# A change to a kernel

A Trainium2 kernel in raw Bass. Each change is traced through the code before it is run; then its result is given, and at the end why.

## The inputs

From the reference program:

~~~python
D_MODEL = 1024
BATCH = 1
SEQ = 256
DEPTH = 4
N_MIXERS = 3
EPS = 1e-6
SB_HEAD_DIM = 64
SB_HEADS = D_MODEL // SB_HEAD_DIM
Q_BLOCK = 128
CHUNK = 128
SG_WIDTH = D_MODEL
SG_GROUPS = 8
SG_HEAD_DIM = SG_WIDTH // SG_GROUPS
SSM_GROUP = 16
SSM_GROUPS = D_MODEL // SSM_GROUP
SSM_STATE = 64
DT_MIN = 1e-3
DT_MAX = 1e-1
D_FF = 2816
CONV_K = 3
N_A = (DEPTH + 2) // 3
N_B = (DEPTH + 1) // 3
N_C = DEPTH // 3
DEPTH_2 = 1
HEAD_DIM = 64
ROPE_DIM = HEAD_DIM // 4
ROPE_THETA = 500000.0
NORM_EPS = 1e-6
ATTN_SCALE = HEAD_DIM ** -0.5
NSA_HEADS = 8
NSA_GROUPS = 2
NSA_REP = NSA_HEADS // NSA_GROUPS
CMP_LEN = 32
CMP_STRIDE = 16
CMP_HIDDEN = 256
SEL_BLOCK = 64
SEL_TOPN = 8
WINDOW = 512
WIN_QBLOCK = 128
NSA_QCHUNK = 64
MOBA_HEADS = 8
MOBA_BLOCK = 256
MOBA_TOPK = 3
MOBA_QCHUNK = 16
PAD_MULT = 256
D_FF_2 = ((-(-8 * D_MODEL // 3)) + 255) // 256 * 256
PLE_DIM = 256
IN_COLS = sum(IN_SPLITS)
IN_CUTS = tuple(int(c) for c in np.cumsum(IN_SPLITS)[:-1])
def setup_inputs(seed=0):
    out = dict(first_inputs(seed))
    for name, value in second_inputs(seed + 1).items():
        if name != "x":
            out[name + "_2"] = value
    return out
def setup_inputs(seed=0):
    import zlib
    import numpy as np
    out = dict(_drawn_inputs(seed))
    spreads = {}
    factors = {'sg_norm_g': 2.926,
     'ssm_lam_re': 8.0,
     'ssm_log_dt': 2.749,
     'ssm_b_re': 3.601,
     'ssm_b_im': 3.583,
     'ssm_c_re': 3.63,
     'ssm_c_im': 3.501,
     'ffn_conv_b': 4.392,
     'nsa_q_gain_2': 6.33,
     'nsa_kc_gain_2': 8.0,
     'nsa_ks_gain_2': 8.0,
     'nsa_kw_gain_2': 8.0,
     'nsa_pe_k_2': 8.0,
     'nsa_pe_v_2': 3.957,
     'moba_q_gain_2': 6.347,
     'moba_k_gain_2': 7.138,
     'g_ple_2': 3.645}
    for name, (base, spread) in spreads.items():
        noise = np.random.default_rng([zlib.crc32(name.encode()), seed]).standard_normal(out[name].shape)
        drawn = base * np.exp(spread * noise) if base else spread * noise
        out[name] = __import__('jax').numpy.asarray(drawn.astype(out[name].dtype))
    for name, factor in factors.items():
        out[name] = (out[name] * factor).astype(out[name].dtype)
    return out
~~~

## The kernel

This version passes the check below. Parts that the changes do not touch are left out, as marked.

~~~python
from contextlib import ExitStack
import numpy as np
import concourse.bass as bass
from concourse import mybir
ALU = mybir.AluOpType
ACT_F = mybir.ActivationFunctionType
AX = mybir.AxisListType
F32 = mybir.dt.float32
F32R = mybir.dt.float32r
I32 = mybir.dt.int32
P = 128
T = 256
D = 1024
KT = D // P
DFF = 2816
NB = DFF // 256
EPS = 1e-6
NEG = -1.0e30
NRAW = 4
NHL = 3
MAGIC = 12582912.0
SCALE = 64 ** -0.5
SEMAPHORE = {name: of for of, names in {
    "s5_prep_dve": ("s5_int", "s5_scale", "s5_bmul", "s5_par", "s5_bbar", "s5_half", "s5_cmask", "s5_rden"),
    "s5_prep_pool": ("s5_exponent", "s5_angle", "s5_den", "s5_rows", "s5_param", "s5_zero", "s5_iota", "s5_table", "s5_mult"),
    "trig_act": ("s5_sin", "s5_abs", "s5_cos", "nsa_sin", "nsa_abs", "nsa_cos"),
    "nsa_prep_dve": ("nsa_turn", "nsa_pos", "nsa_angle", "pos_zero", "nsa_rot"),
# ... lines 28 to 34 stand in the diff
    "cmp_pe": ("dup_out", "ht_turned", "c_kv", "c_tab", "c_scores", "c_turned", "c_out"),
    "cmp_dve": ("kt2", "fl_in", "fl_cut", "hid", "kc_raw", "vc", "c_step", "kc_mean", "rope_kc", "kc", "bd", "sc_top", "c_prob", "cmp_out"),
# ... lines 37 to 39 left out
    "merge_dve": ("gate_mul", "gate_sum"),
# ... lines 41 to 46 stand in the diff
    "lam_in": ("lam0", "lam1", "lam2"),
# ... lines 48 to 59 left out
    def up(self, name, *key, by=1):
        of = SEMAPHORE.get(name, name)
        n = self.count.get(of, 0) + by
        self.count[of] = n
        assert self.value.get((name, key), n if self.final else None) == (n if self.final else None), (name, key)
        self.value[name, key] = n
        return self.handle.get(of), by
    def on(self, name, *key):
        return SEMAPHORE.get(name, name), self.value[name, key] if self.final else 0
# ... lines 69 to 71 left out
    def then_inc(self, sem, by):
        return self
# ... lines 74 to 77 left out
    def wait_ge(self, name, value):
        if self.e is not None and self.seen.get(name, 0) < value:
            self.seen[name] = value
            self.e.wait_ge(self.sig.handle[name], value)
    def matmul(self, *a, **k):
        return NOP if self.e is None else self.e.matmul(*a, **k)
    def transpose(self, *a, **k):
        return NOP if self.e is None else self.e.transpose(*a, **k)
    def activation(self, *a, **k):
        return NOP if self.e is None else self.e.activation(*a, **k)
    def preload_act_table_set(self, *a, **k):
        return NOP if self.e is None else self.e.preload_act_table_set(*a, **k)
    def tensor_tensor(self, *a, **k):
        return NOP if self.e is None else self.e.tensor_tensor(*a, **k)
    def tensor_scalar(self, *a, **k):
        return NOP if self.e is None else self.e.tensor_scalar(*a, **k)
    def scalar_tensor_tensor(self, *a, **k):
        return NOP if self.e is None else self.e.scalar_tensor_tensor(*a, **k)
    def tensor_tensor_reduce(self, *a, **k):
        return NOP if self.e is None else self.e.tensor_tensor_reduce(*a, **k)
# ... lines 98 to 113 left out
def carve(ar, off, *dims):
    n = int(np.prod(dims))
    v = ar[:, off:off + n]
    if len(dims) == 2:
        v = v.rearrange("p (a b) -> p a b", b=dims[1])
    elif len(dims) == 3:
        v = v.rearrange("p (a b c) -> p a b c", b=dims[1], c=dims[2])
    elif len(dims) == 4:
        v = v.rearrange("p (a b c d) -> p a b c d", b=dims[1], c=dims[2], d=dims[3])
    return v
def rows(w, r0, n, c0, c1):
    return w[r0:r0 + n * P, c0:c1].rearrange("(k p) n -> p k n", p=P)
def weight_plan(A):
# ... lines 127 to 132 left out
    def stick(st, wi):
        wq, wo = A["sb_w_qkv"][wi], A["sb_w_o"][wi]
        def qk(s, c):
            tile(("qk", st, s, c), rows(wq, 0, 8, c * D + s * 256, c * D + (s + 1) * 256), 8, 256)
# ... lines 137 to 141 left out
        up, dn = (A["ffn_w_up"][l], A["ffn_w_down"][l]) if l < 4 else (A["w_ffn_in_2"][0], A["w_ffn_out_2"][0])
# ... lines 143 to 145 left out
                    tile(("up", l, s, blk), rows(up, 0, 8, s * DFF + blk * 256, s * DFF + (blk + 1) * 256), 8, 256)
# ... lines 147 to 156 left out
    def s5():
# ... lines 158 to 160 left out
        for hf, c, s in GLU_ORDER:
            tile(("glu", hf, c, s), rows(wg, s * 512, 4, c * D + hf * 512, c * D + (hf + 1) * 512), 4, 512)
    def second():
# ... lines 164 to 174 left out
        for i, (hf, name) in enumerate(((0, "w_up_moba_2"), (0, "w_up_nsa_2"), (1, "w_up_moba_2"), (1, "w_up_nsa_2"))):
# ... lines 176 to 180 left out
    def ple():
# ... lines 182 to 188 left out
class Net:
# ... lines 190 to 192 left out
        self.up, self.on = self.sig.up, self.sig.on
# ... lines 194 to 199 left out
        self.xh = sb("xh", [P, KT, T], F32R)
        self.xl = sb("xl", [P, KT, T], F32R)
        self.oh = sb("oh", [P, KT, T], F32R)
        self.ol = sb("ol", [P, KT, T], F32R)
        self.ar = sb("arena", [P, 10240])
        self.ar2 = sb("arena2", [P, 9216])
        self.ident = sb("ident", [P, P])
# ... lines 207 to 213 left out
        self.mhalf = sb("mhalf", [P, 64])
        self.B = [stack.enter_context(nc.psum_tensor(f"ps{i}", [P, 512], F32)) for i in range(8)]
# ... lines 216 to 220 left out
        self.jk = carve(self.ar, 8192, 2, D)
# ... lines 222 to 224 left out
    def small(self, name, n):
        if name not in self.smalls:
            self.smalls[name] = self.sm[:, self.sm_used:self.sm_used + n]
            self.sm_used += n
            assert self.sm_used <= 640
        return self.smalls[name]
    def gcol(self, i):
        return self.gt[:, i:i + 1]
    def loads(self, sp):
        for i, (key, src, k, n) in enumerate(self.plan):
# ... lines 235 to 240 left out
    def cut_hi(self, ac, key, ahead=NHL - 1):
        last = min(self.index[key] + ahead, len(self.plan) - 1)
        while self.hi_done <= last:
# ... lines 244 to 248 left out
            ac.activation(self.whi[i % NHL][:, 0:k * n], self.raw[i % NRAW][:, 0:k * n], ACT_F.Copy).then_inc(*self.up("hi", i))
            self.hi_done += 1
    def cut_lo(self, dv, key, ahead=NHL - 1):
        last = min(self.index[key] + ahead, len(self.plan) - 1)
        while self.lo_done <= last:
            i = self.lo_done
            _, _, k, n = self.plan[i]
            s = slice(0, k * n)
            dv.wait_ge(*self.on("hi", i))
            dv.tensor_tensor(self.wlo[i % NHL][:, s], self.raw[i % NRAW][:, s], self.whi[i % NHL][:, s].bitcast(F32),
                             ALU.subtract).then_inc(*self.up("lo", i))
            self.lo_done += 1
    def tile(self, pe, *key):
# ... lines 262 to 265 left out
        pe.wait_ge(*self.on("lo", i))
        return (self.whi[i % NHL][:, 0:k * n].rearrange("p (k n) -> p k n", k=k),
                self.wlo[i % NHL][:, 0:k * n].rearrange("p (k n) -> p k n", k=k))
    def mm3(self, pe, o, ah, al, bh, bl, first, last):
        pe.matmul(o, ah, bh, start=first, stop=False)
        pe.matmul(o, ah, bl, start=False, stop=False)
        return pe.matmul(o, al, bh, start=False, stop=last)
# ... lines 273 to 279 stand in the diff
                           k == 0, k == nk - 1)
        return ins
    def tok_major(self, pe, w, nk, k0, nK, ah, al, outs, n, xl_of=None):
        if xl_of is not None:
            pe.wait_ge(*self.on("xl", xl_of, k0 + nk - 1))
# ... lines 285 to 291 left out
    def into_residual(self, pe, w, k0, key, st, first, final):
        outs = [[self.B[4 + 2 * t + j][:, :] for j in range(2)] for t in range(2)]
        hi, lo = (self.xh, self.xl) if st == "second" else (self.oh, self.ol)
        def part(k, t, j):
# ... lines 296 to 303 stand in the diff
                        ins.then_inc(*self.up("sum", st, t, j))
            ins.then_inc(*self.up("tile", *key))
            return
        for k in range(2):
            for t in range(2):
                for j in range(2):
# ... lines 310 to 323 stand in the diff
                pe.wait_ge(*self.on(*m))
        w = self.tile(pe, "proj", st, i)
        for k in (i,) if st == "second" else (2 * i, 2 * i + 1):
            pe.wait_ge(*self.on("ol", st, k))
        self.into_residual(pe, w, 2 * i, ("proj", st, i), st, i == 0, i == 3)
    def setup_pool(self, po):
        po.memset(self.ident[:, :], 0.0).then_inc(*self.up("const", "zero"))
        po.wait_ge(*self.on("const", "zero"))
        po.affine_select(out=self.ident[:, :], in_=self.ident[:, :], compare_op=ALU.not_equal, fill=1.0, base=0,
                         pattern=[[-1, P]], channel_multiplier=1).then_inc(*self.up("const", "ident"))
        po.memset(self.nones[:, :], -1.0).then_inc(*self.up("const", "nones"))
        po.wait_ge(*self.on("const", "nones"))
        po.affine_select(out=self.ntri[:, :], in_=self.nones[:, :], compare_op=ALU.is_ge, fill=0.0, base=0,
                         pattern=[[-1, P]], channel_multiplier=1).then_inc(*self.up("const", "ntri"))
        po.memset(self.hpi[:, :], float(np.pi / 2)).then_inc(*self.up("const", "hpi"))
        po.memset(self.mhalf[:, :], -0.5).then_inc(*self.up("const", "mhalf"))
# ... lines 340 to 347 left out
    def gains_pe(self, pe):
        pe.wait_ge(*self.on("gains_in"))
        pe.wait_ge(*self.on("const", "ident"))
        pe.transpose(self.B[0][:, 0:64], self.ar[0:64, 0:P], self.ident[0:64, 0:64]).then_inc(*self.up("gains_turned"))
# ... lines 352 to 426 stand in the diff
    def conv_buf(self, blk):
        return carve(self.ar, (blk % 2) * 1024, 4, 256)
    def gate_buf(self, blk):
        return carve(self.ar, 2048 + (blk % 2) * 512, 2, 256)
# ... lines 431 to 434 left out
    def ffn_pe(self, pe, l, hook=None):
        st = f"ffn{l}"
        for blk in range(NB + 2):
            if blk < NB:
                for s in range(2):
                    w = self.tile(pe, "up", l, s, blk)
# ... lines 441 to 444 left out
                    for m in range(2):
                        ins = self.feat_major(pe, w, m, 8, self.up_bank(blk, s)[:, m, :], self.xh, self.xl,
                                              xl_of=st if blk == s == m == 0 else None)
# ... lines 448 to 455 left out
    def ffn_act(self, ac, l, hook=None):
        for blk in range(NB + 2):
# ... lines 458 to 478 left out
            if blk < NB and l < 4:
# ... lines 480 to 483 left out
                for s in range(2):
                    ac.wait_ge(*self.on("tile", "up", l, s, blk))
                    for m in range(2):
                        ins = ac.activation(c[:, 2 * s + m, :], self.up_bank(blk, s)[:, m, :], ACT_F.Identity,
                                            scale=self.conv_col(l, blk, 2, s, m), bias=self.conv_col(l, blk, 3, s, m))
# ... lines 489 to 491 left out
    def ffn_dve(self, dv, l, nxt, hook=None):
        st = f"ffn{l}"
# ... lines 494 to 532 left out
    def stick_pe(self, pe, st, early=None):
        qT, kT, v, (m_, _, w_) = self.stick_bufs()
        B, O = self.B, self.B[3]
        def qk(s, c):
            w = self.tile(pe, "qk", st, s, c)
            if s:
                pe.wait_ge(*self.on("qk_out", st, s - 1, c))
            for m in range(2):
                ins = self.feat_major(pe, w, m, 8, B[4 + c][:, m * 256:(m + 1) * 256], self.xh, self.xl,
                                      xl_of=st if s == c == m == 0 else None)
# ... lines 543 to 579 left out
        for n in range(20):
# ... lines 581 to 590 left out
            if n in self.PROJ_FILL:
                more = [("qk_out", st, 3, 1), ("v_act", st, 1), ("v_dve", st, 1)] + ([("sg_ws", 1)] if early else [])
# ... lines 593 to 596 left out
    def stick_act(self, ac, st, early=None):
        qT, kT, v, (_, ln_, w_) = self.stick_bufs()
        B, O = self.B, self.B[3]
# ... lines 600 to 637 left out
    def stick_dve(self, dv, st, nxt, early=None):
        qT, kT, v, (m_, ln_, _) = self.stick_bufs()
        B, O = self.B, self.B[3]
# ... lines 641 to 671 left out
    def stick_pool(self, po, st, early=None):
        _, _, _, (m_, _, w_) = self.stick_bufs()
        def diag(v3):
            d = v3.rearrange("p (a b) -> p a b", b=P)[:, 0:3:2, :]
            return po.affine_select(out=d, in_=d, compare_op=ALU.is_gt, fill=0.0, base=0, pattern=[[0, 2], [1, P]], channel_multiplier=-1)
# ... lines 677 to 707 left out
        B, cst = self.B, self.cst
# ... lines 709 to 730 left out
        B = self.B
# ... lines 732 to 737 left out
                        dv.tensor_copy(self.gt[:, 64:112], B[7][:, 320:368]).then_inc(*self.up("gains2"))
# ... lines 739 to 755 left out
        B = self.B
# ... lines 757 to 781 left out
        uT, vg, _, jk, gb = self.gating_bufs()
        B, ss = self.B, self.small("ssg", 2)
# ... lines 784 to 803 left out
        ss, rs = self.small("ssg", 2), self.small("rsg", 2)
# ... lines 805 to 807 left out
        uT, vg, bB, jk, gb = self.gating_bufs()
        ss, rs = self.small("ssg", 2), self.small("rsg", 2)
# ... lines 810 to 863 left out
        def ts(o, a, s1, s2, op0, op1=None):
# ... lines 865 to 886 left out
        lr, li, z, t1, t2, dt, ar, ai, den, th = (k[x] for x in ("lr", "li", "z", "t1", "t2", "dt", "ar", "ai", "den", "th"))
# ... lines 888 to 918 left out
    def s5_tables_pool(self, po, js):
        p2 = self.s5_views()["p2"]
        m1, m2 = carve(self.ar2, 7168, 4, 2, P), carve(self.ar2, 8192, 4, 2, P)
        for j in js:
            tb = carve(self.ar2, 2048 * (j % 2), 4, 2, 256)
            if j == 0:
                po.wait_ge(*self.on("sg_ws", 1))
            if j >= 2:
                po.wait_ge(*self.on(f"tab_out{j - 2}"))
            po.memset(tb[:, :, 0:1, 0:1], 1.0)
            po.memset(tb[:, :, 1:2, 0:1], 0.0).then_inc(*self.up("s5_table", j, -1))
            for l in range(8):
                n = 1 << l
                lo_ = tb[:, :, :, 0:n]
                cn = p2[:, l, 0, 4 * j:4 * j + 4].unsqueeze(2).unsqueeze(3).to_broadcast([P, 4, 2, n])
                sn = p2[:, l, 1, 4 * j:4 * j + 4].unsqueeze(2).unsqueeze(3).to_broadcast([P, 4, 2, n])
                u1, u2 = m1[:, :, :, 0:n], m2[:, :, :, 0:n]
                po.wait_ge(*self.on("s5_table", j, l - 1))
                po.tensor_tensor(u1, lo_, cn, ALU.mult)
                po.tensor_tensor(u2, lo_, sn, ALU.mult).then_inc(*self.up("s5_mult", j, l))
                po.wait_ge(*self.on("s5_mult", j, l))
                po.tensor_tensor(tb[:, :, 0, n:2 * n], u1[:, :, 0, :], u2[:, :, 1, :], ALU.subtract)
                po.tensor_tensor(tb[:, :, 1, n:2 * n], u1[:, :, 1, :], u2[:, :, 0, :], ALU.add).then_inc(*self.up("s5_table", j, l))
            po.wait_ge(*self.on("s5_table", j, 7))
            po.dma_start(self.tabv[j], tb).then_inc(*self.up(f"tab_out{j}", by=16))
    def s5_io_bufs(self):
        br, bi, m1, m2 = (carve(self.ar2, 512 * i, 32, 16) for i in range(4))
# ... lines 946 to 1001 left out
        br, bi, m1, m2, ob, cr, ci, cm, BT, CT = self.s5_io_bufs()
# ... lines 1003 to 1070 left out
    def s5_pe(self, pe):
        uT, rings, _ = self.s5_bufs()
        _, _, _, _, _, _, _, _, BT, CT = self.s5_io_bufs()
        B = self.B
# ... lines 1075 to 1105 left out
        def glu(hf, c, s):
# ... lines 1107 to 1111 left out
            for t in range(2):
                for k in range(4):
                    kk, tt_ = 4 * s + k, slice(t * P, (t + 1) * P)
# ... lines 1115 to 1130 left out
        for hf in range(2):
# ... lines 1132 to 1135 left out
        B = self.B
# ... lines 1137 to 1168 left out
        for hf in range(2):
# ... lines 1170 to 1196 left out
    def s5_dve(self, dv, nxt):
        uT, R, tabs = self.s5_bufs()
        mag, B = self.s5_views()["mag"], self.B
        self.cut_lo(dv, ("su", 0))
        for n in range(36):
# ... lines 1202 to 1236 left out
            if n >= 4 and n % 4 == 3:
# ... lines 1238 to 1240 left out
                if j >= 2:
                    dv.wait_ge(*self.on("ol", "s5", j - 2))
                dv.scalar_tensor_tensor(y, uT[:, j, :], self.gcol(96 + j), B[2 + j % 2][:, 0:256], ALU.mult, ALU.add).then_inc(*self.up("y_mid", j))
                dv.wait_ge(*self.on("oh", "s5", j))
                dv.tensor_tensor(self.ol[:, j, :], y, self.oh[:, j, :].bitcast(F32), ALU.subtract).then_inc(*self.up("ol", "s5", j))
# ... lines 1246 to 1250 left out
        for hf in range(2):
            self.cut_lo(dv, ("glu", hf, 1, 1))
            self.cut_lo(dv, ("glu", hf, 0, 1))
            for t in range(2):
                g = self.ar[:, 2048 + 512 * (2 * hf + t):2560 + 512 * (2 * hf + t)]
                dv.wait_ge(*self.on("glu_gate", hf, t))
                dv.wait_ge(*(self.on("tile", "glu", hf, 0, 1) if t else self.on("glu_first", hf, 0, 1)))
# ... lines 1258 to 1264 stand in the diff
             "ROTC": carve(a2, 6464, 2, 8), "REP": carve(a2, 6480, 8, 16), "BDM": carve(a2, 6608, 8), "DUP": carve(a2, 6624, 2, P),
             "PE_T": carve(a2, 6880, 2, 16), "W2": carve(a2, 6912, 2, 2, 64), "PST": carve(a2, 7168, 2, P), "BD": carve(a2, 7424, 8, 64),
             "KC": carve(a2, 7936, 2, 64), "VC": carve(a2, 8064, 2, 64), "KCT": carve(a2, 8192, 16), "HID": carve(a2, 8208, 2, 2, 30),
             "SCR": carve(a2, 8336, 256), "PS": carve(a2, 8600, 2, 256), "FG": carve(self.ar, 6144, D), "FG2": carve(self.ar, 7168, D)}
        for name, n in (("iv", 8), ("an", 24), ("sn", 24), ("cs", 24), ("rt", 24), ("pf", 3)):
            v[name] = self.small(name, n)
        v["pi"] = self.small("pi", 3).bitcast(I32)
        return v
    def nsa_prep_pool(self, po):
# ... lines 1274 to 1276 left out
        po.wait_ge(*self.on("x_new", "ffn3", 1, 1))
# ... lines 1278 to 1287 left out
        diag = CM[:, 0:3:2, :]
        po.affine_select(out=diag, in_=diag, compare_op=ALU.is_ge, fill=NEG, base=0, pattern=[[0, 2], [-1, P]], channel_multiplier=1)
        po.affine_select(out=CM2, in_=CM2, compare_op=ALU.is_ge, fill=NEG, base=-31, pattern=[[P, 2], [-16, 16]], channel_multiplier=1)
        po.affine_select(out=REP[0:16, :, :], in_=REP[0:16, :, :], compare_op=ALU.not_equal, fill=1.0, base=0,
                         pattern=[[0, 8], [-1, 16]], channel_multiplier=1)
        po.affine_select(out=BDM, in_=BDM, compare_op=ALU.is_ge, fill=0.0, base=0, pattern=[[-16, 8]],
                         channel_multiplier=1).then_inc(*self.up("nsa_const", "half"))
        po.wait_ge(*self.on("nsa_const", "half"))
        po.memset(CM2[:, :, 15:16], NEG)
        po.affine_select(out=BDM, in_=BDM, compare_op=ALU.is_ge, fill=0.0, base=15, pattern=[[16, 8]], channel_multiplier=-1)
# ... lines 1298 to 1314 left out
        po.tensor_tensor(v["FG2"], v["FG"], v["FG"], ALU.mult).then_inc(*self.up("fg2"))
    def nsa_prep_pe(self, pe):
        v = self.nsa_views()
        def at(blk):
# ... lines 1319 to 1325 left out
    def nsa_prep_act(self, ac):
        v = self.nsa_views()
        def at(blk):
# ... lines 1329 to 1335 left out
    def nsa_prep_dve(self, dv):
        v = self.nsa_views()
        def at(blk):
# ... lines 1339 to 1343 left out
            if blk == 7:
# ... lines 1345 to 1355 left out
                dv.tensor_scalar(t1, t1, MAGIC, None, ALU.subtract).then_inc(*self.up("nsa_turn", 2))
                for i, c in enumerate((6.28125, 2029.0 / 2 ** 20, 2 * np.pi - 6.28125 - 2029.0 / 2 ** 20)):
                    dv.wait_ge(*self.on("nsa_turn", 2 + i))
                    dv.scalar_tensor_tensor(an, t1, -float(c), an, ALU.mult, ALU.add).then_inc(*self.up("nsa_turn", 3 + i))
                dv.wait_ge(*self.on("nsa_turn", 5))
                dv.tensor_scalar(an, an, -3.1415925, 3.1415925, ALU.max, ALU.min).then_inc(*self.up("nsa_angle"))
            if blk == 8:
                dv.wait_ge(*self.on("nsa_cos"))
                dv.wait_ge(*self.on("nsa_const", "all"))
                for i, n in enumerate(("cs", "sn")):
                    dv.tensor_copy(v["ROT"][:, i, :, :], v[n].rearrange("p (a b) -> p a b", b=8)[:, 0:2, :])
# ... lines 1367 to 1414 stand in the diff
    BLOCK_BANKS = {"qm": (2, 3), "km": (0, 1), "vm": (6, 7), "qn": (2, 3), "kvn": (0, 1), "mix": (2, 3)}
# ... lines 1416 to 1431 left out
        st = self.small("cmp_st", 48)
# ... lines 1433 to 1436 left out
        N, V, B = self.nsa_views(), self.mix_views(), self.B
# ... lines 1438 to 1513 left out
    def y_turn_pe(self, pe, V, p, bank):
# ... lines 1515 to 1526 left out
        for k in range(2):
            for t in range(2):
                kt = 2 * p + k
# ... lines 1530 to 1540 left out
        B, QT, VV, side = self.B, V["QT"], V["VV"], self.B[7]
# ... lines 1542 to 1642 left out
        N, V, B = self.nsa_views(), self.mix_views(), self.B
# ... lines 1644 to 1786 left out
    def second_dve(self, dv, nxt):
        N, V, B = self.nsa_views(), self.mix_views(), self.B
# ... lines 1789 to 1867 left out
        for i in range(4):
            br = 1 - i % 2
            self.cut_lo(dv, ("mup", i))
            for s in range(2):
                s2 = 2 * (i // 2) + s
# ... lines 1873 to 1887 left out
    def attend_dve(self, dv, N, V):
        B, side, OA = self.B, self.B[7], V["OA"]
# ... lines 1890 to 1893 left out
        def step(ins, n):
            ins.then_inc(*self.up("c_step", n))
            dv.wait_ge(*self.on("c_step", n))
        dv.wait_ge(*self.on("nsa_const", "all"))
        dv.wait_ge(*self.on("mix_out", 1))
        for n in range(28):
# ... lines 1900 to 1966 left out
            if n == 5:
# ... lines 1968 to 1974 left out
                dv.tensor_tensor(sc16, sc16, mx.unsqueeze(2).to_broadcast([P, 16, 16]), ALU.subtract).then_inc(*self.up("sc_top"))
            if n == 6:
# ... lines 1977 to 1980 left out
                r2 = rcp.rearrange("p (t h) -> p t h", t=2)
# ... lines 1982 to 1991 left out
    def ple_pe(self, pe):
        B, ps = self.B, self.nsa_views()["PS"]
        pe.wait_ge(*self.on("p_in"))
        for kk in range(2):
            for t in range(2):
                ins = pe.transpose(B[0][:, kk * 256 + t * P:kk * 256 + (t + 1) * P], ps[:, t, kk * P:(kk + 1) * P], self.ident[:, :])
        ins.then_inc(*self.up("p_turned"))
        w = self.tile(pe, "pp")
# ... lines 2000 to 2006 stand in the diff
                for k in range(8):
                    pe.wait_ge(*self.on("xl", "ple", 7))
                    ins = self.mm3(pe, B[4 + c][:, t * 256:(t + 1) * 256], self.xh[:, k, t * P:(t + 1) * P], self.xl[:, k, t * P:(t + 1) * P],
                                   w[0][:, k, :], w[1][:, k, :], k == 0, k == 7)
            ins.then_inc(*self.up("tile", "pg", c))
    def ple_act(self, ac):
        pj, sg = self.ple_bufs()
        B = self.B
        ac.wait_ge(*self.on("p_turned"))
        for kk in range(2):
# ... lines 2017 to 2023 stand in the diff
                ac.activation(pj[:, t, j * 512:(j + 1) * 512], B[2 * t + j][:, :], ACT_F.Copy).then_inc(*self.up("pj", t, j))
# ... lines 2025 to 2029 left out
    def ple_dve(self, dv):
        pj, sg = self.ple_bufs()
        dv.wait_ge(*self.on("oh", "p"))
        for kk in range(2):
# ... lines 2034 to 2040 stand in the diff
            cc = slice(c * 256, (c + 1) * 256)
# ... lines 2042 to 2054 left out
    def sync(self, sp):
        self.setup_sp(sp)
        self.loads(sp)
# ... lines 2058 to 2084 stand in the diff
        self.norm_act(ac, "stick0", 0, more=lambda: self.cut_hi(ac, ("qk", "stick0", 0, 0), 0))
        self.stick_act(ac, "stick0")
        self.norm_act(ac, "ffn0", 8)
# ... lines 2088 to 2101 left out
        self.norm_act(ac, "second", 104, more=lambda: ac.wait_ge(*self.on("nsa_rot")))
        self.second_act(ac)
        self.norm_act(ac, "ffn4", 72)
        self.ffn_act(ac, 4)
# ... lines 2106 to 2135 stand in the diff
        self.norm_pe(pe, "gate")
        self.gating_pe(pe)
        self.norm_pe(pe, "ffn1")
# ... lines 2139 to 2157 left out
        for run in (net.sync, net.gpsimd, net.scalar, net.vector, net.tensor):
# ... lines 2159 to 2188 left out
~~~

## The check

Each version is built for the chip and then run in the instruction-level simulator with its race detector on. The run must end, and the outputs must be finite and agree with the reference within bounds. A version can fail by a data race, a semaphore race, a deadlock, NaN or inf, wrong values, a read of memory that it has not written, or a refusal by the build. The simulator fills memory that was never written with NaN and refuses most reads of bytes that still belong to an earlier tile.

## Change 1, to the kernel above

~~~diff
--- before.py
+++ after.py
@@ -28,7 +28,7 @@
     "const_pool": ("const", "nsa_const", "fg2", "ws_masked"),
     "gating_dve": ("vg_mean", "vg_sq1", "vg_scaled", "sg_mid", "sg_prod"),
     "gating_act": ("vg", "vg_sq", "gu_out"),
-    "norm_dve": ("mean", "scaled", "x_norm", "fn", "fn_sum"),
+    "norm_dve": ("part", "scaled", "x_norm", "fn", "fn_sum"),
     "rstd_pool": ("rstd", "fn_rstd", "vg_rstd", "turn_rstd", "kc_rstd", "moba_scaled", "rope_pool", "rope_moba"),
     "prep_turned_pe": ("gains_turned", "cv_turned", "ws_turned", "s5_turned", "pe_turned", "p_turned"),
     "prep_out_dve": ("gains", "gains2", "conv_in", "sg_ws", "prep_out"),
@@ -41,6 +41,7 @@
     "soft_dve": ("a_max", "a_nmax", "a_recip", "a_scale"),
     "stick_dve": ("zm", "zl", "m_sum"),
     "stick_act": ("z_exp", "ln1p", "w_exp"),
+    "resid_dve": ("x_half", "x_new"),
     "ple_dve": ("pg_prod", "x_out"),
     "ple_act": ("pj", "pg_sig"),
     "rows_in": ("cv_in0", "cv_in1", "cv_in2", "cv_in3", "g_in0", "g_in1", "g_in2", "g_in3", "g_in4", "g_in5"),
@@ -273,7 +274,7 @@
     def feat_major(self, pe, w, m, nk, o, ah, al, k0=0, xl_of=None, ol_of=None):
         for k in range(nk):
             if xl_of is not None:
-                pe.wait_ge(*self.on("xl", xl_of, max(k0 + k, 1)))
+                pe.wait_ge(*self.on("xl", xl_of, k0 + k))
             if ol_of is not None:
                 pe.wait_ge(*self.on("ol", ol_of, k0 + k))
             ins = self.mm3(pe, o, w[0][:, k, m * P:(m + 1) * P], w[1][:, k, m * P:(m + 1) * P], ah[:, k0 + k, :], al[:, k0 + k, :],
@@ -296,8 +297,8 @@
             return self.mm3(pe, outs[t][j], hi[:, k0 + k, t * P:(t + 1) * P], lo[:, k0 + k, t * P:(t + 1) * P],
                             w[0][:, k, j * 512:(j + 1) * 512], w[1][:, k, j * 512:(j + 1) * 512], first and k == 0, final and k == 1)
         if final:
-            for j in range(2):
-                for t in range(2):
+            for t in range(2):
+                for j in range(2):
                     part(0, t, j)
                     ins = part(1, t, j)
                     if (t, j) != (1, 1):
@@ -310,14 +311,23 @@
                     ins = part(k, t, j)
         ins.then_inc(*self.up("tile", *key))
     def add_residual(self, dv, st, nxt, key):
-        for j in range(2):
-            for t in range(2):
-                if (t, j) != (1, 1):
+        for t in range(2):
+            for j in range(2):
+                xs, b = self.x[:, t, j * 512:(j + 1) * 512], self.B[4 + 2 * t + j]
+                if (t, j) == (1, 1):
+                    self.rstd(dv, nxt, 0)
+                    dv.wait_ge(*self.on("tile", *key))
+                    dv.tensor_tensor(xs[:, 0:256], b[:, 0:256], xs[:, 0:256], ALU.add).then_inc(*self.up("x_half", nxt))
+                    dv.tensor_tensor(xs[:, 256:512], b[:, 256:512], xs[:, 256:512], ALU.add).then_inc(*self.up("x_new", nxt, 1, 1))
+                else:
                     dv.wait_ge(*self.on("sum", st, t, j))
-                else:
-                    dv.wait_ge(*self.on("tile", *key))
-                xs = self.x[:, t, j * 512:(j + 1) * 512]
-                dv.tensor_tensor(xs, self.B[4 + 2 * t + j][:, :], xs, ALU.add).then_inc(*self.up("x_new", nxt, t, j))
+                    dv.tensor_tensor(xs, b[:, :], xs, ALU.add).then_inc(*self.up("x_new", nxt, t, j))
+        self.rstd(dv, nxt, 1)
+    def rstd(self, dv, st, t):
+        if st == "second":
+            self.final_rstd_dve(dv, t)
+        else:
+            self.rstd_dve(dv, st, t)
     def out_proj_pe(self, pe, st, i, more=()):
         if i == 0:
             for m in more:
@@ -352,75 +362,99 @@
     def gains_dve(self, dv):
         dv.wait_ge(*self.on("gains_turned"))
         dv.tensor_copy(self.gt[:, 0:64], self.B[0][:, 0:64]).then_inc(*self.up("gains"))
-    def wait_x(self, e, st, t, j):
+    NORM_BANKS = {"stick0": (4, 5, 0, 1, 2, 3, 6, 7), "stick1": (4, 5, 0, 1, 2, 3, 6, 7), "s5": (4, 5, 0, 1, 2, 3, 6, 7),
+                  "ffn2": (0, 1, 4, 5, 6, 7, 2, 3), "ple": (4, 5, 6, 7)}
+    def norm_banks(self, st):
+        return self.NORM_BANKS.get(st, (0, 1, 2, 3, 4, 5, 6, 7))
+    def turned_at(self, st, kt):
+        banks = self.norm_banks(st)
+        n = KT // len(banks)
+        return self.B[banks[kt // n]], (kt % n) * 256
+    def bank_read(self, st, b):
+        if st == "ffn2":
+            return (b % 4) // 2, 1 - b // 4
+        return ((b - 4) // 2, b % 2) if b >= 4 else None
+    def diag(self, st):
+        return carve(self.ar, 2048, 2, P) if st == "second" else carve(self.ar, 8192, 2, P)
+    def wait_x(self, e, st, t, j, half=False):
         if st == "stick0":
             e.wait_ge(*self.on(f"x_in{t}{j}"))
+        elif half:
+            e.wait_ge(*self.on("x_half", st))
         else:
             e.wait_ge(*self.on("x_new", st, t, j))
-    def norm_act(self, ac, st, gcol, banks=(0, 1, 2, 3), more=None):
-        ss = self.small("ss" + st, 4)
-        for j in range(2):
-            for t in range(2):
-                c = slice(j * 512, (j + 1) * 512)
-                self.wait_x(ac, st, t, j)
+    def norm_act(self, ac, st, gcol, more=None):
+        ss = self.small("ss" + st, 5)
+        for t in range(2):
+            for j in range(2):
+                last = t == j == 1
+                c = slice(j * 512, 768 if last else (j + 1) * 512)
+                self.wait_x(ac, st, t, j, last)
                 ac.activation(self.jk[:, t, c], self.x[:, t, c], ACT_F.Square,
-                              accum_out=ss[:, 2 * j + t:2 * j + t + 1]).then_inc(*self.up("squared", st, t, j))
+                              accum_out=ss[:, 2 * t + j:2 * t + j + 1]).then_inc(*self.up("squared", st, t, j))
+        if st == "second":
+            self.wait_x(ac, st, 1, 1)
+            ac.activation(self.jk[:, 1, 768:1024], self.x[:, 1, 768:1024], ACT_F.Square, accum_out=ss[:, 4:5]).then_inc(*self.up("squared", st, 1, 2))
         if more:
             more()
-        self.turned_act(ac, st, gcol, banks)
-    def turned_act(self, ac, st, gcol, banks):
-        for p in range(4):
-            ac.wait_ge(*self.on("x_turned", st, p))
-            ac.wait_ge(*self.on("gains"))
-            if gcol >= 64:
-                ac.wait_ge(*self.on("gains2"))
-            for kk in range(2):
-                kt = 2 * p + kk
-                ac.activation(self.xh[:, kt, :], self.B[banks[p]][:, kk * 256:(kk + 1) * 256], ACT_F.Copy,
-                              scale=self.gcol(gcol + kt)).then_inc(*self.up("xh", st, kt))
-    def norm_pool(self, po, st):
-        ss, rs = self.small("ss" + st, 4), self.small("rs" + st, 2)
-        po.wait_ge(*self.on("const", "mhalf"))
-        po.wait_ge(*self.on("mean", st, 1))
-        po.tensor_tensor(rs, ss[:, 0:2], self.mhalf[:, 0:2], ALU.pow).then_inc(*self.up("rstd", st))
-    def norm_dve(self, dv, st, gcol, banks=(0, 1, 2, 3), more=None):
-        ss, rs = self.small("ss" + st, 4), self.small("rs" + st, 2)
+        self.turned_act(ac, st, gcol)
+    def turned_act(self, ac, st, gcol):
+        n = KT // len(self.norm_banks(st))
+        ac.wait_ge(*self.on("gains"))
+        if gcol >= 64:
+            ac.wait_ge(*self.on("gains2"))
+        for kt in range(KT):
+            b, c = self.turned_at(st, kt)
+            ac.wait_ge(*self.on("x_turned", st, kt // n))
+            ac.activation(self.xh[:, kt, :], b[:, c:c + 256], ACT_F.Copy, scale=self.gcol(gcol + kt)).then_inc(*self.up("xh", st, kt))
+    def rstd_dve(self, dv, st, t):
+        ss, rs, dg = self.small("ss" + st, 5), self.small("rs" + st, 6), self.diag(st)
+        if t == 0:
+            dv.wait_ge(*self.on("squared", st, 0, 1))
+            dv.tensor_scalar(rs[:, 2:3], ss[:, 0:1], ss[:, 1:2], D * EPS, ALU.add, ALU.add).then_inc(*self.up("part", st, 0))
+        else:
+            xb = self.x[:, 1, 768:1024]
+            dv.wait_ge(*self.on("squared", st, 1, 0))
+            dv.tensor_scalar(rs[:, 4:5], ss[:, 2:3], D * EPS, None, ALU.add)
+            self.wait_x(dv, st, 1, 1)
+            dv.tensor_tensor_reduce(self.jk[:, 1, 768:1024], xb, xb, 1.0, 0.0, ALU.mult, ALU.add, ss[:, 4:5]).then_inc(*self.up("part", st, 1, 0))
+            dv.wait_ge(*self.on("part", st, 1, 0))
+            dv.wait_ge(*self.on("squared", st, 1, 1))
+            dv.tensor_scalar(rs[:, 3:4], ss[:, 4:5], ss[:, 3:4], rs[:, 4:5], ALU.add, ALU.add).then_inc(*self.up("part", st, 1))
+        dv.wait_ge(*self.on("rstd", st, t))
+        if st == "stick0":
+            dv.wait_ge(*self.on("const", "ident"))
+        dv.tensor_scalar(dg[:, t, :], self.ident[:, :], rs[:, t:t + 1], 32.0, ALU.mult, ALU.mult).then_inc(*self.up("scaled", st, t))
+    def rstd_pool(self, po, st):
+        rs = self.small("rs" + st, 6)
         for t in range(2):
-            dv.wait_ge(*self.on("squared", st, t, 0))
-        dv.tensor_scalar(ss[:, 0:2], ss[:, 0:2], 1.0 / D, EPS, ALU.mult, ALU.add).then_inc(*self.up("mean", st, 0))
+            po.wait_ge(*self.on("part", st, t))
+            if st == "stick0":
+                po.wait_ge(*self.on("const", "mhalf"))
+            po.tensor_tensor(rs[:, t:t + 1], rs[:, 2 + t:3 + t], self.mhalf[:, 0:1], ALU.pow).then_inc(*self.up("rstd", st, t))
+    def turned_dve(self, dv, st, gcol):
+        n = KT // len(self.norm_banks(st))
+        for kt in range(KT):
+            b, c = self.turned_at(st, kt)
+            dv.wait_ge(*self.on("xh", st, n * (kt // n) + n - 1))
+            dv.scalar_tensor_tensor(self.xl[:, kt, :], b[:, c:c + 256], self.gcol(gcol + kt), self.xh[:, kt, :].bitcast(F32),
+                                    ALU.mult, ALU.subtract).then_inc(*self.up("xl", st, kt))
+    def norm_pe(self, pe, st):
+        banks, dg = self.norm_banks(st), self.diag(st)
+        n = KT // len(banks)
+        if st == "stick0":
+            self.gains_pe(pe)
+            pe.wait_ge(*self.on("gains"))
         for t in range(2):
-            dv.wait_ge(*self.on("squared", st, t, 1))
-        dv.wait_ge(*self.on("mean", st, 0))
-        dv.scalar_tensor_tensor(ss[:, 0:2], ss[:, 2:4], 1.0 / D, ss[:, 0:2], ALU.mult, ALU.add).then_inc(*self.up("mean", st, 1))
-        dv.wait_ge(*self.on("rstd", st))
-        for k in range(4):
-            c = slice(k * 256, (k + 1) * 256)
-            for t in range(2):
-                ins = dv.tensor_scalar(self.jk[:, t, c], self.x[:, t, c], rs[:, t:t + 1], None, ALU.mult)
-            ins.then_inc(*self.up("scaled", st, k))
-        if more:
-            more()
-        self.turned_dve(dv, st, gcol, banks)
-    def turned_dve(self, dv, st, gcol, banks):
-        for p in range(4):
-            dv.wait_ge(*self.on("xh", st, 2 * p + 1))
-            for kk in range(2):
-                kt = 2 * p + kk
-                dv.scalar_tensor_tensor(self.xl[:, kt, :], self.B[banks[p]][:, kk * 256:(kk + 1) * 256], self.gcol(gcol + kt),
-                                        self.xh[:, kt, :].bitcast(F32), ALU.mult, ALU.subtract).then_inc(*self.up("xl", st, kt))
-    def norm_pe(self, pe, st, banks=(0, 1, 2, 3), more=None):
-        if more:
-            more()
-        for p in range(4):
-            pe.wait_ge(*self.on("scaled", st, p))
-            if st == "stick0" and p == 0:
-                pe.wait_ge(*self.on("gains"))
-            for kk in range(2):
-                for t in range(2):
-                    kt = 2 * p + kk
-                    ins = pe.transpose(self.B[banks[p]][:, kk * 256 + t * P:kk * 256 + (t + 1) * P],
-                                       self.jk[:, t, kt * P:(kt + 1) * P], self.ident[:, :])
-            ins.then_inc(*self.up("x_turned", st, p))
+            pe.wait_ge(*self.on("scaled", st, t))
+            for kt in range(KT):
+                b, c = self.turned_at(st, kt)
+                read = self.bank_read(st, banks[kt // n]) if st != "stick0" and t == 0 else None
+                if read:
+                    pe.wait_ge(*self.on("x_new", st, *read))
+                ins = pe.matmul(b[:, c + t * P:c + (t + 1) * P], self.x[:, t, kt * P:(kt + 1) * P], dg[:, t, :], start=True, stop=True)
+                if t and kt % n == n - 1:
+                    ins.then_inc(*self.up("x_turned", st, kt // n))
     def conv_col(self, l, blk, k, s, m):
         o = l * 132 + k * 44 + s * 22 + blk * 2 + m if k < 3 else 528 + l * 44 + s * 22 + blk * 2 + m
         return self.cv[:, o:o + 1]
@@ -1258,7 +1292,13 @@
                 dv.tensor_tensor(g, g, self.glu_bank(hf, 0, t)[:, :], ALU.mult).then_inc(*self.up("glu_prod", hf, t))
                 xs = self.x[:, t, hf * 512:(hf + 1) * 512]
                 dv.wait_ge(*self.on("glu_prod", hf, t))
-                dv.tensor_tensor(xs, xs, g, ALU.add).then_inc(*self.up("x_new", nxt, t, hf))
+                if hf and t:
+                    self.rstd_dve(dv, nxt, 0)
+                    dv.tensor_tensor(xs[:, 0:256], xs[:, 0:256], g[:, 0:256], ALU.add).then_inc(*self.up("x_half", nxt))
+                    dv.tensor_tensor(xs[:, 256:512], xs[:, 256:512], g[:, 256:512], ALU.add).then_inc(*self.up("x_new", nxt, 1, 1))
+                else:
+                    dv.tensor_tensor(xs, xs, g, ALU.add).then_inc(*self.up("x_new", nxt, t, hf))
+        self.rstd_dve(dv, nxt, 1)
     def nsa_views(self):
         a2 = self.ar2
         v = {"CM": carve(a2, 5632, 3, P), "CM2": carve(a2, 6016, 2, 16), "GG": carve(a2, 6048, 6, 64), "ROT": carve(a2, 6432, 2, 2, 8),
@@ -1367,48 +1407,60 @@
                     dv.tensor_copy(v["ROTC"][0:16, i, :], v[n][0:16, 16:24])
                 dv.tensor_tensor(self.gt[:, 104:112], self.gt[:, 104:112], self.gt[:, 64:72], ALU.mult).then_inc(*self.up("nsa_rot"))
         return at
+    def final_rstd_dve(self, dv, t):
+        st, v = "second", self.nsa_views()
+        s1, s2, rs, dg = self.small("sssecond", 5), self.small("sf2", 5), self.small("rsf", 12), self.diag("second")
+        if t == 0:
+            dv.wait_ge(*self.on("fg2"))
+        parts = [(0, 0, 512, 0), (1, 512, 1024, 1)] if t == 0 else [(2, 0, 512, 0), (3, 512, 768, 1), (4, 768, 1024, 2)]
+        for o, lo, hi, j in parts:
+            dv.wait_ge(*self.on("squared", st, t, j))
+            dv.tensor_tensor_reduce(self.fn_junk(o), self.jk[:, t, lo:hi], v["FG2"][:, lo:hi], 1.0, 0.0, ALU.mult, ALU.add,
+                                    s2[:, o:o + 1]).then_inc(*self.up("fn_sum", o))
+        n = [0]
+        def step(ins):
+            n[0] += 1
+            ins.then_inc(*self.up("fn", t, n[0]))
+            dv.wait_ge(*self.on("fn", t, n[0]))
+        o = 2 * t
+        r1, r2, m1, m2 = (rs[:, 6 * t + i:6 * t + i + 1] for i in range(4))
+        q = rs[:, 6 * t + 4:6 * t + 5]
+        step(dv.tensor_scalar(m1, s1[:, o:o + 1], s1[:, o + 1:o + 2], D * EPS, ALU.add, ALU.add))
+        if t:
+            step(dv.tensor_tensor(m1, m1, s1[:, 4:5], ALU.add))
+        dv.wait_ge(*self.on("fn_sum", 1 if t == 0 else 4))
+        dv.tensor_tensor(m2, s2[:, o:o + 1], s2[:, o + 1:o + 2], ALU.add).then_inc(*self.up("part", st, t, 0))
+        if t:
+            dv.wait_ge(*self.on("part", st, t, 0))
+            step(dv.tensor_tensor(m2, m2, s2[:, 4:5], ALU.add))
+        dv.wait_ge(*self.on("part", st, t, 0))
+        dv.wait_ge(*self.on("fn_rstd", t))
+        step(dv.tensor_scalar(m2, m2, r1, r1, ALU.mult, ALU.mult))
+        dv.tensor_scalar(m2, m2, EPS, None, ALU.add).then_inc(*self.up("part", st, t, 1))
+        dv.tensor_scalar(q, r1, 32.0, None, ALU.mult).then_inc(*self.up("part", st, t, 2))
+        dv.wait_ge(*self.on("part", st, t, 2))
+        dv.wait_ge(*self.on("rstd", st, t))
+        dv.tensor_scalar(dg[:, t, :], self.ident[:, :], q, r2, ALU.mult, ALU.mult).then_inc(*self.up("scaled", st, t))
+    def final_rstd_pool(self, po):
+        rs = self.small("rsf", 12)
+        for t in range(2):
+            r1, r2, m1, m2 = (rs[:, 6 * t + i:6 * t + i + 1] for i in range(4))
+            po.wait_ge(*self.on("part", "second", t, 0))
+            po.tensor_tensor(r1, m1, self.mhalf[:, 0:1], ALU.pow).then_inc(*self.up("fn_rstd", t))
+            po.wait_ge(*self.on("part", "second", t, 1))
+            po.tensor_tensor(r2, m2, self.mhalf[:, 0:1], ALU.pow).then_inc(*self.up("rstd", "second", t))
+    def fn_junk(self, o):
+        at = (0, 512, 1024, 1536, 1792, 2048)
+        return self.ar[:, at[o]:at[o + 1]]
     def final_norm_dve(self, dv):
-        st, v, D_ = "second", self.nsa_views(), float(D)
-        s1, s2, rs = self.small("sssecond", 4), self.small("sf2", 4), self.small("rsf", 4)
-        dv.wait_ge(*self.on("fg2"))
-        for j in range(2):
-            c = slice(j * 512, (j + 1) * 512)
-            for t in range(2):
-                o = 2 * j + t
-                dv.wait_ge(*self.on("squared", st, t, j))
-                dv.tensor_tensor_reduce(self.ar[:, o * 512:o * 512 + 512], self.jk[:, t, c], v["FG2"][:, c], 1.0, 0.0, ALU.mult, ALU.add,
-                                        s2[:, o:o + 1]).then_inc(*self.up("fn_sum", o))
-        dv.tensor_tensor(s1[:, 0:2], s1[:, 0:2], s1[:, 2:4], ALU.add).then_inc(*self.up("fn", 0))
-        dv.wait_ge(*self.on("fn", 0))
-        dv.tensor_scalar(s1[:, 0:2], s1[:, 0:2], 1.0 / D_, EPS, ALU.mult, ALU.add).then_inc(*self.up("mean", st, 0))
-        dv.wait_ge(*self.on("fn_sum", 3))
-        dv.tensor_tensor(s2[:, 0:2], s2[:, 0:2], s2[:, 2:4], ALU.add).then_inc(*self.up("fn", 1))
-        dv.wait_ge(*self.on("fn", 1))
-        dv.tensor_scalar(s2[:, 0:2], s2[:, 0:2], 1.0 / D_, None, ALU.mult).then_inc(*self.up("fn", 2))
-        dv.wait_ge(*self.on("fn_rstd"))
-        for i in range(2):
-            dv.wait_ge(*self.on("fn", 2 + i))
-            dv.tensor_tensor(s2[:, 0:2], s2[:, 0:2], rs[:, 0:2], ALU.mult).then_inc(*self.up("fn", 3 + i))
-        dv.wait_ge(*self.on("fn", 4))
-        dv.tensor_scalar(s2[:, 0:2], s2[:, 0:2], EPS, None, ALU.add).then_inc(*self.up("mean", st, 1))
-        dv.wait_ge(*self.on("rstd", st))
-        for k in range(4):
-            c = slice(k * 256, (k + 1) * 256)
-            for t in range(2):
-                ins = dv.tensor_scalar(self.jk[:, t, c], self.x[:, t, c], rs[:, t:t + 1], rs[:, 2 + t:3 + t], ALU.mult, ALU.mult)
-            ins.then_inc(*self.up("scaled", st, k))
-        self.turned_dve(dv, st, 104, (0, 1, 2, 3))
+        v, rs = self.nsa_views(), self.small("rsf", 12)
+        self.turned_dve(dv, "second", 104)
+        dv.wait_ge(*self.on("x_turned", "second", 7))
         for t in range(2):
             for c in (0, 512):
                 xs = self.x[:, t, c:c + 512]
-                ins = dv.scalar_tensor_tensor(xs, xs, rs[:, t:t + 1], v["FG"][:, c:c + 512], ALU.mult, ALU.mult)
+                ins = dv.scalar_tensor_tensor(xs, xs, rs[:, 6 * t + 4:6 * t + 5], v["FG"][:, c:c + 512], ALU.mult, ALU.mult)
         ins.then_inc(*self.up("x_norm"))
-    def final_norm_pool(self, po):
-        s1, s2, rs = self.small("sssecond", 4), self.small("sf2", 4), self.small("rsf", 4)
-        po.wait_ge(*self.on("mean", "second", 0))
-        po.tensor_tensor(rs[:, 0:2], s1[:, 0:2], self.mhalf[:, 0:2], ALU.pow).then_inc(*self.up("fn_rstd"))
-        po.wait_ge(*self.on("mean", "second", 1))
-        po.tensor_tensor(rs[:, 2:4], s2[:, 0:2], self.mhalf[:, 0:2], ALU.pow).then_inc(*self.up("rstd", "second"))
     HEADS = (("qm", 12, 8), ("km", 20, 8), ("qn", 0, 8), ("kvn", 8, 4))
     SQ_USE = {(name, t): 2 * i + t for i, name in enumerate(("qm", "km", "qn", "kvn")) for t in range(2)}
     SQ_KEY = [(name, t) for name in ("qm", "km", "qn", "kvn") for t in range(2)]
@@ -2000,7 +2052,7 @@
         pe.wait_ge(*self.on("ol", "p"))
         outs = [[B[2 * t + j][:, :] for j in range(2)] for t in range(2)]
         self.tok_major(pe, w, 2, 0, 2, self.oh, self.ol, outs, 512).then_inc(*self.up("tile", "pp"))
-        self.norm_pe(pe, "ple", (4, 5, 6, 7))
+        self.norm_pe(pe, "ple")
         for c in range(4):
             w = self.tile(pe, "pg", c)
             for t in range(2):
@@ -2017,7 +2069,7 @@
             ins = ac.activation(self.oh[:, kk, :], B[0][:, kk * 256:(kk + 1) * 256], ACT_F.Copy)
         ins.then_inc(*self.up("oh", "p"))
         self.cut_hi(ac, ("pp",))
-        self.norm_act(ac, "ple", 80, (4, 5, 6, 7))
+        self.norm_act(ac, "ple", 80)
         ac.wait_ge(*self.on("tile", "pp"))
         for t in range(2):
             for j in range(2):
@@ -2034,7 +2086,7 @@
             ins = dv.tensor_tensor(self.ol[:, kk, :], self.B[0][:, kk * 256:(kk + 1) * 256], self.oh[:, kk, :].bitcast(F32), ALU.subtract)
         ins.then_inc(*self.up("ol", "p"))
         self.cut_lo(dv, ("pp",))
-        self.norm_dve(dv, "ple", 80, (4, 5, 6, 7))
+        self.turned_dve(dv, "ple", 80)
         dv.wait_ge(*self.on("pj", 1, 1))
         for c in range(4):
             self.cut_lo(dv, ("pg", c))
@@ -2058,27 +2110,28 @@
         self.stores(sp)
     def gpsimd(self, po):
         self.setup_pool(po)
-        self.norm_pool(po, "stick0")
+        self.rstd_pool(po, "stick0")
         self.stick_pool(po, "stick0", self.early_pool(po))
-        self.norm_pool(po, "ffn0")
+        self.rstd_pool(po, "ffn0")
         self.s5_params_pool(po)
-        self.s5_tables_pool(po, range(0, 3))
-        self.norm_pool(po, "gate")
+        self.s5_tables_pool(po, range(0, 1))
+        self.rstd_pool(po, "gate")
         self.gating_pool(po)
-        self.norm_pool(po, "ffn1")
-        self.s5_tables_pool(po, range(3, 8))
+        self.s5_tables_pool(po, range(1, 2))
+        self.rstd_pool(po, "ffn1")
+        self.s5_tables_pool(po, range(2, 8))
         self.s5_io_pool(po)
-        self.norm_pool(po, "s5")
+        self.rstd_pool(po, "s5")
         self.s5_pool(po)
-        self.norm_pool(po, "ffn2")
-        self.norm_pool(po, "stick1")
+        self.rstd_pool(po, "ffn2")
+        self.rstd_pool(po, "stick1")
         self.stick_pool(po, "stick1")
-        self.norm_pool(po, "ffn3")
+        self.rstd_pool(po, "ffn3")
         self.nsa_prep_pool(po)
-        self.final_norm_pool(po)
+        self.final_rstd_pool(po)
         self.second_pool(po)
-        self.norm_pool(po, "ffn4")
-        self.norm_pool(po, "ple")
+        self.rstd_pool(po, "ffn4")
+        self.rstd_pool(po, "ple")
     def scalar(self, ac):
         self.hi_done = 0
         ac.preload_act_table_set("natural_log_exp_and_others")
@@ -2106,30 +2159,34 @@
         self.ple_act(ac)
     def vector(self, dv):
         self.lo_done = 0
-        self.norm_dve(dv, "stick0", 0, more=lambda: (self.gains_dve(dv), self.cut_lo(dv, ("qk", "stick0", 0, 0), 0)))
+        self.rstd_dve(dv, "stick0", 0)
+        self.rstd_dve(dv, "stick0", 1)
+        self.gains_dve(dv)
+        self.cut_lo(dv, ("qk", "stick0", 0, 0), 0)
+        self.turned_dve(dv, "stick0", 0)
         self.stick_dve(dv, "stick0", "ffn0", self.early_dve(dv))
-        self.norm_dve(dv, "ffn0", 8)
+        self.turned_dve(dv, "ffn0", 8)
         self.ffn_dve(dv, 0, "gate", self.s5_prep_dve(dv, 0))
-        self.norm_dve(dv, "gate", 16)
+        self.turned_dve(dv, "gate", 16)
         self.gating_dve(dv, "ffn1")
-        self.norm_dve(dv, "ffn1", 24)
+        self.turned_dve(dv, "ffn1", 24)
         self.ffn_dve(dv, 1, "s5", self.s5_prep_dve(dv, 1))
-        self.norm_dve(dv, "s5", 32)
+        self.turned_dve(dv, "s5", 32)
         self.s5_dve(dv, "ffn2")
-        self.norm_dve(dv, "ffn2", 40)
+        self.turned_dve(dv, "ffn2", 40)
         self.ffn_dve(dv, 2, "stick1")
-        self.norm_dve(dv, "stick1", 48)
+        self.turned_dve(dv, "stick1", 48)
         self.stick_dve(dv, "stick1", "ffn3")
-        self.norm_dve(dv, "ffn3", 56)
+        self.turned_dve(dv, "ffn3", 56)
         self.ffn_dve(dv, 3, "second", self.nsa_prep_dve(dv))
         self.final_norm_dve(dv)
         self.second_dve(dv, "ffn4")
-        self.norm_dve(dv, "ffn4", 72)
+        self.turned_dve(dv, "ffn4", 72)
         self.ffn_dve(dv, 4, "ple")
         self.ple_dve(dv)
     def tensor(self, pe):
         self.tiles_used = 0
-        self.norm_pe(pe, "stick0", more=lambda: self.gains_pe(pe))
+        self.norm_pe(pe, "stick0")
         self.stick_pe(pe, "stick0", self.early_pe(pe))
         self.norm_pe(pe, "ffn0")
         self.ffn_pe(pe, 0, self.s5_prep_pe(pe, 0))
~~~

### Trace

1. The diff, hunk by hunk.
 - SEMAPHORE: "mean" becomes "part" in `norm_dve`; "x_half" and "x_new" share a new `resid_dve`.
 - `feat_major` waits on xl k rather than max(k,1).
 - `into_residual` and `add_residual` go t-major; (1,1) is split into two 256-column halves around `rstd`.
 - The norm: a diagonal matrix at ar 8192 (2048 for "second"), matmul with x as stationary, eight PSUM banks instead of four (still four for ple), smalls of 5 and 6 columns.
 - `s5_dve`: the same split. The final norm: `final_rstd_dve`, `final_rstd_pool`, junk at ar 0..2048.
 - ple callers; the Pool order (tables 0 / 1 / 2..7); the vector and tensor sequences.

2. Arithmetic. `rs[:, 2:3]` is ss0 + ss1 + D*EPS, and Pool raises it to -0.5. The diagonal is ident × rs × 32, and 32 = sqrt(1024), so the factor is 1/sqrt(mean+EPS). `x[:, t, kt*P..]` as stationary and dg as moving give x.T @ diag, the scaled transpose. For t=1 the sum is ss2 + D*EPS, ss3 over 512:768, and ss4 over 768:1024 from DVE; the columns are covered once. Operands are SBUF, the output is fp32 PSUM with 128 columns, legal for TensorE. The two pointer scalars in `rs[:, 3:4]` have one dtype.

3. Final norm. r1 = (S+D·EPS)^-0.5, so S2·r1·r1 is the mean of the squared normalised x·g; EPS is added; r2 is its -0.5 power; q = 32·r1. That is the old pair. For t=1, part(second,1,0) rises before `m2` takes s2[4]. Does Pool read m2 too early? On that count Pool reads only m1, already closed by `step`; it reads m2 only after part(second,1,1), which follows the last add. Closed.

4. Overlap of dg with jk. jk is ar 8192..10240, so dg is jk[:,0,0:256]. ACT writes it in squared(0,0); DVE writes dg after `dv.wait_ge(*self.on("squared", st, 0, 1))`, a later ACT count. ACT's t=1 squares start at 9216 and DVE's reduce at 9984, both clear. The next norm's Square comes after ACT waited on the last x_turned, so PE has finished reading dg. For "second" jk must survive, and dg is at 2048..2304 while `fn_junk` ends at 2048 (0,512,1024,1536,1792,2048): disjoint. Conv and gate buffers of ffn3 lie there, but squared(second,0,1) follows x_new(0,1), which follows a down projection that consumed the last block. Fine.

5. Deadlock: DVE now waits for squared(nxt,0,1) before taking (1,1). ACT needs x_new(0,0), x_new(0,1) only; both are issued before. PE raises the tile without waiting on DVE's residual adds or rstd 0. Then DVE issues x_half, x_new(1,1), and rstd 1 waits for squared(1,1), which needs x_half. No cycle. In `s5_dve` the order is (0,0), (1,0), (0,1), then rstd 0 at hf=t=1: both t=0 halves have been issued.

6. Deadlock at ple: DVE runs both rstds before `ple_dve`, hence before `up("ol","p")`. ACT needs p_turned, then cut_hi of pp and two ahead. PE gives p_turned before waiting on ol p. The cut two ahead reuses a high slot of the tile before pp, whose low part and matmuls belong to ffn4. ACT therefore reaches its squares. No cycle in the printed lines.

7. Deadlock at "second": DVE waits for fg2 before x_new(second,1,1). `nsa_prep_pool` prints a wait on x_new ffn3 only, long done; its hidden lines do not decide. ACT's wait on nsa_rot follows its squares, and nsa_rot is raised in the block-8 hook. It closes.

8. PSUM before the norm. Banks 4 to 7 hold the down projection. bank_read gives 4→(0,0), 5→(0,1), 6→(1,0), 7→(1,1), matching `self.B[4 + 2 * t + j]`, and PE waits on x_new for it in the t=0 pass. Waiting there on x_new(1,1) cannot block, since DVE issues it after scaled(0) independently of PE. Banks 0 to 3 had their readers before scaled(0) in ACT and DVE order. For ffn2 the `glu_bank` mapping is left out, but DVE's product reads of all four parts precede rstd 0 in program order and ACT's gates precede its squares, so scaled(0) covers them. The stick0 gains copy from B[0] is closed by `pe.wait_ge(*self.on("gains"))`.

9. Accumulation bits. Each matmul is `start=True, stop=True`. The Trainium skill's PSUM page says such a start clears bits of the bank, not data; the t=0 half survives the t=1 write.

10. PSUM after the turn. DVE reads bank kt after xh of that bank's last tile, so ACT and DVE never share a bank; for ple n=2 and the wait is on xh 2p+1. PE's next write: stick begins at B[4], which is bank of kt 0, and waits xl(0). By m=1 all eight xl counts have been met. ple waits for xl 7. FFN's up_bank, gating's first outputs and s5's first outputs are left out; banks 4..7 newly hold tiles, so a first output there with an xl count below that of the tile its bank holds would collide. The printed lines show no such write; "second" begins in banks 0 to 3 by BLOCK_BANKS where printed.

11. x hazards. PE's t=0 reads touch x[:,0] while DVE changes x[:,1]; disjoint. The last norm overwrites x only after `x_turned` 7. DVE's read of 768:1024 follows wait_x on its own x_new, so the same-engine read-after-write has a semaphore; for rs[4:5] the later part(1,0) count follows it in DVE's FIFO.

12. Semaphores. part, scaled, fn, fn_sum rise only on DVE; rstd and fn_rstd only on Pool; keys are distinct. x_half and x_new are both DVE. Stick0 takes x_in11 in place of x_half, which has no increment there.

13. Pool order. Tables 1 and 2 move later; j=2 still waits tab_out0, and tb slots alternate 0 and 2048. Table 1 now overlaps gating's tail with m1/m2 at ar2 7168..9216; gating_bufs is left out.

14. Smalls. Eleven norms: ss +11, ten rs +40, sf2 +1, rsf +8, so 60 columns more against 640. The total cannot be formed; the norms now take 132.

15. Weighing. No certain fault follows from the printed lines. The riskiest access is PE writing banks 4 to 7 while the residual is still being read, closed by `pe.wait_ge(*self.on("x_new", st, *read))`. What remains are unseen first output banks, the unseen gating buffers beside table 1 and the small-column total. The forecast is that the version should pass.

Verdict before the run: it passes the check (chance of passing: 76 in 100).

### Result

The version passed the check. It also gave the right result on a Trainium2 chip.

## Why change 1 passed

A near version was refused by the build:

~~~text
AssertionError: tensor_scalar on nc.gpsimd: op0=add and op1=pow must each be one of bypass, add, subtract, mult, max, min, is_equal, is_gt, is_ge, is_le, is_lt, the Pool engine's TENSOR_SCALAR op set (neuron-cc: NCC_IXCG966 "Instruction engine check failed (Pool)"; a bit-vector op pair is a Vector-engine-only form there, NCC_IBIR766). not_equal and the bit-vector ops run on nc.vector.tensor_scalar; divide, pow, mod and abs_max on neither engine's tensor_scalar
  line 2218, in <lambda>: block.gpsimd(lambda e: net.gpsimd(Eng(e, sig)))
  line 2111, in gpsimd: self.rstd_pool(po, "stick0")
[cut]
~~~

From that version to this one:

~~~diff
--- before.py
+++ after.py
@@ -410,14 +410,16 @@
     def rstd_dve(self, dv, st, t):
         ss, rs, dg = self.small("ss" + st, 5), self.small("rs" + st, 6), self.diag(st)
-        dv.wait_ge(*self.on("squared", st, t, 0))
-        dv.tensor_scalar(rs[:, 2 + 2 * t:3 + 2 * t], ss[:, 2 * t:2 * t + 1], D * EPS, None, ALU.add).then_inc(*self.up("part", st, t, 0))
-        part = rs[:, 2 + 2 * t:3 + 2 * t]
-        dv.wait_ge(*self.on("part", st, t, 0))
-        if t:
+        if t == 0:
+            dv.wait_ge(*self.on("squared", st, 0, 1))
+            dv.tensor_scalar(rs[:, 2:3], ss[:, 0:1], ss[:, 1:2], D * EPS, ALU.add, ALU.add).then_inc(*self.up("part", st, 0))
+        else:
+            xb = self.x[:, 1, 768:1024]
+            dv.wait_ge(*self.on("squared", st, 1, 0))
+            dv.tensor_scalar(rs[:, 4:5], ss[:, 2:3], D * EPS, None, ALU.add)
             self.wait_x(dv, st, 1, 1)
-            dv.tensor_tensor_reduce(self.jk[:, 1, 768:1024], self.x[:, 1, 768:1024], self.x[:, 1, 768:1024], 1.0, 0.0, ALU.mult, ALU.add,
-                                    ss[:, 4:5]).then_inc(*self.up("part", st, t, 1))
-            dv.wait_ge(*self.on("part", st, t, 1))
-            dv.tensor_tensor(rs[:, 5:6], part, ss[:, 4:5], ALU.add).then_inc(*self.up("part", st, t, 2))
+            dv.tensor_tensor_reduce(self.jk[:, 1, 768:1024], xb, xb, 1.0, 0.0, ALU.mult, ALU.add, ss[:, 4:5]).then_inc(*self.up("part", st, 1, 0))
+            dv.wait_ge(*self.on("part", st, 1, 0))
+            dv.wait_ge(*self.on("squared", st, 1, 1))
+            dv.tensor_scalar(rs[:, 3:4], ss[:, 4:5], ss[:, 3:4], rs[:, 4:5], ALU.add, ALU.add).then_inc(*self.up("part", st, 1))
         dv.wait_ge(*self.on("rstd", st, t))
         if st == "stick0":
@@ -425,10 +427,10 @@
         dv.tensor_scalar(dg[:, t, :], self.ident[:, :], rs[:, t:t + 1], 32.0, ALU.mult, ALU.mult).then_inc(*self.up("scaled", st, t))
     def rstd_pool(self, po, st):
-        ss, rs = self.small("ss" + st, 5), self.small("rs" + st, 6)
+        rs = self.small("rs" + st, 6)
         for t in range(2):
-            part, last = (rs[:, 5:6], ss[:, 3:4]) if t else (rs[:, 2:3], ss[:, 1:2])
-            po.wait_ge(*self.on("part", st, t, 2 * t))
-            po.wait_ge(*self.on("squared", st, t, 1))
-            po.tensor_scalar(rs[:, t:t + 1], last, part, -0.5, ALU.add, ALU.pow).then_inc(*self.up("rstd", st, t))
+            po.wait_ge(*self.on("part", st, t))
+            if st == "stick0":
+                po.wait_ge(*self.on("const", "mhalf"))
+            po.tensor_tensor(rs[:, t:t + 1], rs[:, 2 + t:3 + t], self.mhalf[:, 0:1], ALU.pow).then_inc(*self.up("rstd", st, t))
     def turned_dve(self, dv, st, gcol):
         n = KT // len(self.norm_banks(st))
@@ -1424,8 +1426,8 @@
         r1, r2, m1, m2 = (rs[:, 6 * t + i:6 * t + i + 1] for i in range(4))
         q = rs[:, 6 * t + 4:6 * t + 5]
-        step(dv.tensor_scalar(m1, s1[:, o:o + 1], D * EPS, None, ALU.add))
+        step(dv.tensor_scalar(m1, s1[:, o:o + 1], s1[:, o + 1:o + 2], D * EPS, ALU.add, ALU.add))
+        if t:
+            step(dv.tensor_tensor(m1, m1, s1[:, 4:5], ALU.add))
         dv.wait_ge(*self.on("fn_sum", 1 if t == 0 else 4))
-        if t:
-            step(dv.tensor_tensor(m1, m1, s1[:, 3:4], ALU.add))
         dv.tensor_tensor(m2, s2[:, o:o + 1], s2[:, o + 1:o + 2], ALU.add).then_inc(*self.up("part", st, t, 0))
         if t:
@@ -1441,11 +1443,11 @@
         dv.tensor_scalar(dg[:, t, :], self.ident[:, :], q, r2, ALU.mult, ALU.mult).then_inc(*self.up("scaled", st, t))
     def final_rstd_pool(self, po):
-        s1, rs = self.small("sssecond", 5), self.small("rsf", 12)
+        rs = self.small("rsf", 12)
         for t in range(2):
             r1, r2, m1, m2 = (rs[:, 6 * t + i:6 * t + i + 1] for i in range(4))
             po.wait_ge(*self.on("part", "second", t, 0))
-            po.tensor_scalar(r1, s1[:, 4:5] if t else s1[:, 1:2], m1, -0.5, ALU.add, ALU.pow).then_inc(*self.up("fn_rstd", t))
+            po.tensor_tensor(r1, m1, self.mhalf[:, 0:1], ALU.pow).then_inc(*self.up("fn_rstd", t))
             po.wait_ge(*self.on("part", "second", t, 1))
-            po.tensor_scalar(r2, m2, -0.5, None, ALU.pow).then_inc(*self.up("rstd", "second", t))
+            po.tensor_tensor(r2, m2, self.mhalf[:, 0:1], ALU.pow).then_inc(*self.up("rstd", "second", t))
     def fn_junk(self, o):
         at = (0, 512, 1024, 1536, 1792, 2048)
~~~

The easiest place to break was the per-half rstd, which must add three terms (four for t=1) and then take the power -0.5 on Pool. The near version fused the last add and the power on Pool: `po.tensor_scalar(rs[:, t:t + 1], last, part, -0.5, ALU.add, ALU.pow)`. The build refused it at `self.rstd_pool(po, "stick0")`: Pool's TENSOR_SCALAR ops exclude pow. That rule comes from the message.

This version adds on DVE, `dv.tensor_scalar(rs[:, 2:3], ss[:, 0:1], ss[:, 1:2], D * EPS, ALU.add, ALU.add)`, and leaves Pool only `po.tensor_tensor(rs[:, t:t + 1], rs[:, 2 + t:3 + t], self.mhalf[:, 0:1], ALU.pow)`. The old `norm_pool` used the same tensor-tensor pow with `mhalf`.

The last adds moved from Pool to DVE and their waits moved with them: DVE waits on `squared`, and Pool waits on `part` for the finished sum, plus `const` `mhalf` at stick0. The near version's `final_rstd_pool` held add/pow and a lone pow in the same form, so the same rule would likely refuse them (not run). The final sums moved to DVE likewise, with `step(dv.tensor_tensor(m1, m1, s1[:, 4:5], ALU.add))` for t=1.

The trace in hindsight. The forecast was right, but step 2 checked the TensorE operands and the two pointer scalars and not whether Pool may run pow, the point on which the near version fell; "Pool raises it to -0.5" was left untested.

Step 1's "halves around `rstd`" misplaces them: both halves stand after rstd 0 and before rstd 1, as step 5 has it.

Step 7, "prints a wait on x_new ffn3 only", is false: `po.wait_ge(*self.on("nsa_const", "half"))` is printed too, on Pool's own increment.

Step 8, "independently of PE", is false: DVE issues x_new(1,1) after `dv.wait_ge(*self.on("tile", *key))`, a PE increment, though one PE issued before `norm_pe`.

Steps 6, 7, 8, 10 and 13 rested partly on left-out lines. The pass settles the small-column limit of 640, and shows no fault from unseen first output banks or gating buffers.

To carry over. When a reduction's tail moves to Pool or is fused there, check each op against the set that Pool allows for that very instruction: here pow built as tensor_tensor with a constant tile and was refused as tensor_scalar.
